# A change to a kernel

A Trainium2 kernel in Tile for eight cores. Each change is traced through the code before it is run; then its result is given, and at the end why.

## The inputs

From the reference program:

~~~python
D_MODEL = 2048
BATCH = 1
SEQ = 256
DEPTH = 1
GLA_WIDTH = D_MODEL // 2
ATT_WIDTH = D_MODEL - GLA_WIDTH
MIX_WIDTH = GLA_WIDTH + ATT_WIDTH
GLA_HEADS = 4
GLA_DV = GLA_WIDTH // GLA_HEADS
GLA_DK = GLA_DV // 2
GLA_QK = GLA_HEADS * GLA_DK
GLA_GATE_RANK = 16
GLA_GATE_TAU = 16.0
GLA_CHUNK = 64
ATT_HD = 128
ATT_HEADS = ATT_WIDTH // ATT_HD
DIL_CONFIGS = ((128, 1), (512, 4), (2048, 16))
ATT_BLOCK = 128
ROPE_THETA = 10000.0
D_FF = 5632
FFN_RESIDUAL_WEIGHT = 0.5
EPS = 1e-6
IN_SIZES = (GLA_QK, GLA_QK, GLA_WIDTH, GLA_GATE_RANK, GLA_WIDTH, ATT_WIDTH, ATT_WIDTH, ATT_WIDTH)
D_IN = sum(IN_SIZES)
kernel_name = "hymba_gla_dilated_macaron_layer"
_drawn_inputs = setup_float32
def setup_float32(seed: int = 0) -> dict:
    key = jax.random.key(0)
    ks = jax.random.split(key, 20)
    f32 = jnp.float32
    def w(k_, shape, fan_in):
        return jax.random.normal(k_, shape, f32) * (fan_in ** -0.5)
    def gain(k_, n):
        return 1.0 + 0.02 * jax.random.normal(k_, (DEPTH, n), f32)
    return {
        "x": jax.random.normal(ks[0], (BATCH, SEQ, D_MODEL), f32),
        "ffn1_norm": gain(ks[1], D_MODEL),
        "ffn1_w_gate": w(ks[2], (DEPTH, D_MODEL, D_FF), D_MODEL),
        "ffn1_w_up": w(ks[3], (DEPTH, D_MODEL, D_FF), D_MODEL),
        "ffn1_w_down": w(ks[4], (DEPTH, D_FF, D_MODEL), D_FF),
        "mix_norm": gain(ks[5], D_MODEL),
        "w_in": w(ks[6], (DEPTH, D_MODEL, D_IN), D_MODEL),
        "gla_gate_up": w(ks[7], (DEPTH, GLA_GATE_RANK, GLA_QK), GLA_GATE_RANK),
        "gla_gate_bias": 0.1 * jax.random.normal(ks[8], (DEPTH, GLA_QK), f32),
        "gla_out_norm": gain(ks[9], GLA_DV),
        "att_q_norm": gain(ks[10], ATT_HD),
        "att_k_norm": gain(ks[11], ATT_HD),
        "w_out": w(ks[12], (DEPTH, MIX_WIDTH, D_MODEL), MIX_WIDTH),
        "ffn2_norm": gain(ks[13], D_MODEL),
        "ffn2_w_gate": w(ks[14], (DEPTH, D_MODEL, D_FF), D_MODEL),
        "ffn2_w_up": w(ks[15], (DEPTH, D_MODEL, D_FF), D_MODEL),
        "ffn2_w_down": w(ks[16], (DEPTH, D_FF, D_MODEL), D_FF),
    }
def setup_float32(seed=0):
    import zlib
    import numpy as np
    out = dict(_drawn_inputs(seed))
    spreads = {}
    factors = {'ffn1_norm': 5.268,
     'mix_norm': 3.346,
     'gla_gate_bias': 3.629,
     'gla_out_norm': 7.094,
     'att_q_norm': 8.0,
     'att_k_norm': 8.0,
     'ffn2_norm': 7.601}
    for name, (base, spread) in spreads.items():
        noise = np.random.default_rng([zlib.crc32(name.encode()), seed]).standard_normal(out[name].shape)
        drawn = base * np.exp(spread * noise) if base else spread * noise
        out[name] = __import__('jax').numpy.asarray(drawn.astype(out[name].dtype))
    for name, factor in factors.items():
        out[name] = (out[name] * factor).astype(out[name].dtype)
    return out
def setup_inputs():
    return {k: jnp.asarray(v).astype(jnp.bfloat16) for k, v in setup_float32(0).items()}
~~~

## The kernel

This version passes the check below. Parts that the changes do not touch are left out, as marked.

~~~python
import math
import numpy as np
import ml_dtypes
import concourse.bass as bass
from concourse import mybir
BF = mybir.dt.bfloat16
F32 = mybir.dt.float32
AF = mybir.ActivationFunctionType
ALU = mybir.AluOpType
AX = mybir.AxisListType
ET = mybir.EngineType
G = [list(range(8))]
C8 = ("core_a", "core_b", "hbm")
EPS = 1e-6
NEG = -1.0e30
T = 128
def input_shard_spec():
    return {
        "ffn1_w_gate": (None, None, C8),
        "ffn1_w_up": (None, None, C8),
        "ffn1_w_down": (None, C8, None),
        "ffn2_w_gate": (None, None, C8),
        "ffn2_w_up": (None, None, C8),
        "ffn2_w_down": (None, None, C8),
        "w_out": (None, None, C8),
        "mix_norm": (None, C8),
        "ffn2_norm": (None, C8),
    }
# ... lines 29 to 65 left out
def kernel(tc, ins, outs):
# ... lines 67 to 73 left out
    PE, V, A, P, S = nc.tensor, nc.vector, nc.scalar, nc.gpsimd, nc.sync
# ... lines 75 to 80 left out
    ):
        def bank(dt=F32):
            return pp.tile([128, 512 if dt == F32 else 1024], dt, tag="bank", name="bank")
        def psv(t, *shape):
            n = int(np.prod(shape))
            v = t[:, 0:n]
            if len(shape) == 2:
                v = v.rearrange("p (a b) -> p a b", a=shape[0])
            elif len(shape) == 3:
                v = v.rearrange("p (a b c) -> p a b c", a=shape[0], b=shape[1])
            return v
        b0 = [bp.tile([128, 2048], BF, name=f"b0_{h}") for h in range(2)]
        b1 = [bp.tile([128, 2048], BF, name=f"b1_{h}") for h in range(2)]
        ss2 = [bp.tile([128, T], F32, name=f"ss2_{h}") for h in range(2)]
        ss3 = [bp.tile([128, T], F32, name=f"ss3_{h}") for h in range(2)]
        wi = wp.tile([128, 16, 784], BF, name="wi")
# ... lines 97 to 105 left out
        fin = [t[:].rearrange("p (r j f) -> p r j f", j=2, r=8) for t in b1]
        xt = [tp.tile([128, 2048], BF, name=f"xt_{h}", tag="s4", bufs=6) for h in range(2)]
        ident = bp.tile([128, 128], BF, name="ident")
        vrow = bp.tile([128, 128], BF, name="vrow")
        vrow2 = bp.tile([128, 128], BF, name="vrow2")
        wgu = wp.tile([128, 16, 1472], BF, tag="wgu", name="wgu1")
        V.memset(ident[:], 1.0)
        V.memset(vrow[:], 0.0)
        P.affine_select(out=ident[:], in_=ident[:], pattern=[[-1, 128]], compare_op=ALU.is_equal, fill=0.0, base=0, channel_multiplier=1)
        A.dma_start(out=vrow[0:16, :], in_=ins["ffn1_norm"][0].rearrange("(k p) -> k p", p=128))
        wz = bp.tile([128, 512], BF, name="wz")
        V.memset(wz[:], 0.0)
        V.memset(vrow2[:], 0.0)
        def warm(n):
            b = bank()
            for i in range(n):
                PE.matmul(b[:], wz[:, 0:128], wz[:], start=i == 0, stop=i == n - 1)
        hist = []
        def after(ins_, dep):
            tc.add_manual_dep(ins_.ins, dep.ins.name, mybir.DependencyInfo(mybir.DependencyClass.Sync, mybir.DependencyReason.DATA), reason="behind a broadcast")
        hold = [None]
        def ld(o_, i_, pace=None):
            ins_ = S.dma_start(out=o_, in_=i_)
            if hold[0] is not None:
                after(ins_, hold[0])
                hold[0] = None
            if pace and len(hist) >= pace:
                tc.add_manual_dep(ins_.ins, hist[-pace].ins.name, mybir.DependencyInfo(mybir.DependencyClass.Sync, mybir.DependencyReason.DATA), reason="pace the queue")
            hist.append(ins_)
        def load_gu(w, gate, up, c, pace=None, n=2):
            gr, ur = (a[0].rearrange("(k p) n -> p k n", p=128) for a in (gate, up))
            ld(w[:, c : c + n, 0:704], gr[:, c : c + n, :], pace)
            ld(w[:, c : c + n, 768:1472], ur[:, c : c + n, :], pace)
        def gu_tails(w, c, n):
            P.tensor_copy(w[:, c : c + n, 704:768], w[:, c : c + n, 1408:1472])
        def load_x(c):
            for h in range(2):
                ld(xt[h][:, 512 * c : 512 * c + 512], x[0, h * T : (h + 1) * T, 512 * c : 512 * c + 512])
# ... lines 144 to 161 left out
        wd = wp.tile([128, 6, 2048], BF, tag="wd", name="wd1")
        P.memset(wd[64:128, 5, :], 0.0)
        xo = bp.tile([128, 2, 256], BF, name="xo")
        guw = bp.tile([128, 128], BF, name="guw")
# ... lines 166 to 183 left out
        bfc = bp.tile([128, 896], BF, name="bfc")
        ftc = bp.tile([128, 640], F32, name="ftc")
# ... lines 186 to 189 left out
        wo = wp.tile([128, 4, 2, 2, 256], BF, name="wo")
# ... lines 191 to 206 left out
        def load2(n):
            for _ in range(n):
                next(l2, None)
        epsc = bp.tile([128, 1], F32, name="epsc")
        P.memset(epsc[:], EPS)
        onec = bp.tile([128, 1], F32, name="onec")
        P.memset(onec[:], 1.0)
        ones_b = bp.tile([128, 128], BF, name="ones_b")
        P.memset(ones_b[:], 1.0)
        ones_hd = bp.tile([128, 128], BF, name="ones_hd")
        P.memset(ones_hd[:], 1.0 / 128)
        ones_dv = bp.tile([128, 128], BF, name="ones_dv")
        P.memset(ones_dv[:], 1.0 / 256)
        ones_f = bp.tile([128, 128], F32, name="ones_f")
        P.memset(ones_f[:], 1.0)
        inv_f = bp.tile([128, 128], F32, name="inv_f")
        P.memset(inv_f[:], 1.0 / (16 * 2048))
        hT = [bp.tile([128, 6, T], BF, name=f"hT_{h}") for h in range(2)]
        for h in range(2):
            P.memset(hT[h][64:128, 5, :], 0.0)
        epsm = bp.tile([128, 128], F32, name="epsm")
        P.memset(epsm[:], EPS / (16 * 2048))
        eps2 = bp.tile([128, 1], F32, name="eps2")
        P.memset(eps2[:], EPS * EPS)
        ropeC = bp.tile([128, 2, 256], F32, name="ropeC")
        ropeS = bp.tile([128, 2, 256], F32, name="ropeS")
        gf = bp.tile([128, 16], F32, name="gf")
        n2f, n3f = gf[:, 0:2], gf[:, 2:4]
        n1 = bp.tile([128, 16], F32, name="n1")
        kz = [bp.tile([128, 2, 128], BF, name=f"kz_{h}") for h in range(2)]
        for h in range(2):
            P.memset(kz[h][:], 0.0)
        def vec_cols(dst, rows):
            bt = bank(BF)
            PE.transpose(bt[:, 0:128], rows[:], ident[:])
            V.tensor_copy(dst[:], bt[:, 0:16])
        def rope_tables():
            V.tensor_scalar_mul(gf[:, 9:10], gf[:, 6:7], 128 ** -0.5)
            for i, c in ((0, 9), (1, 7)):
                V.tensor_scalar_mul(ropeC[:, i, :], cosT, gf[:, c : c + 1])
                V.tensor_scalar_mul(ropeS[:, i, :], sinT, gf[:, c : c + 1])
        cc_cm = tc.collective(replica_groups=G, shared_outs=shared, sems=28)
        with cc_cm as cc:
# ... lines 250 to 267 left out
            def send(dst, src, **kw):
                s = sems.pop()
                n = cc.remote_dma_broadcast_einops(dst, src, remote_sem=s, **kw)
                return lambda: cc.wait_inc(s, n, acquire=[dst])
            def a2a(dst, src):
                return send(dst, src, rearrange="R p S f -> S p R f")
            def ag(dst, src, pat="R p f -> S p R f"):
                return send(dst, src, repeat=pat)
            def rsqrt(dst, src, bias=None, scale=1.0):
                A.activation(dst, src, AF.Ln, bias=(epsc if bias is None else bias)[:, 0:1], scale=scale)
                A.activation(dst, dst, AF.Exp, scale=-0.5)
            xT = [tp.tile([128, 16, T], BF, name=f"xT_{h}", tag="s4", bufs=6) for h in range(2)]
            rb1 = [bp.tile([128, T], F32, name=f"rb1_{h}") for h in range(2)]
            rbh = [bp.tile([128, T], F32, name=f"rbh_{h}") for h in range(2)]
            def xpose(h, q):
                pt = bank(BF)
                pv = psv(pt, 4, T)
                for k in range(4):
                    kt = q * 4 + k
                    PE.transpose(pv[:, k, :], xt[h][:, kt * 128 : (kt + 1) * 128], ident[:])
                V.tensor_tensor(
                    out=xT[h][:, q * 4 : q * 4 + 4, :], in0=pv,
                    in1=n1[:, q * 4 : q * 4 + 4].unsqueeze(2).to_broadcast([128, 4, T]), op=ALU.mult,
                )
            ssx = bp.tile([128, 2], F32, name="ssx")
            def x_ss(h):
                junk = tp.tile([128, 2048], BF, name="junk", tag="s4", bufs=6)
                A.activation(junk[:], xt[h][:], AF.Square, accum_out=ssx[:, h : h + 1])
            dgs = [None, None]
            def x_rstd(h):
                rs = tp.tile([128, 1], F32, name="rs1", tag="c", bufs=8)
                rsqrt(rs[:], ssx[:, h : h + 1], scale=1.0 / 2048)
                dgs[h] = tp.tile([128, 128], F32, name="dg", tag="h", bufs=8)
                V.tensor_scalar_mul(dgs[h][:], ident[:], rs[:, 0:1])
            def x_rstd2():
                b = bank()
                for h in range(2):
                    PE.matmul(b[:, h * T : (h + 1) * T], ones_f[:], dgs[h][:], start=h == 0, stop=h == 1, skip_group_check=True)
                for h in range(2):
                    V.tensor_copy(rb1[h][:], b[:, h * T : (h + 1) * T])
                    V.tensor_scalar_mul(rbh[h][:], rb1[h][:], 0.5)
            def gu_banks():
                return [bank() for _ in range(3)]
            def gu_kt(w, xk, banks, kt):
                f, l = kt == 0, kt == 15
                b0, b1, b2 = banks
                for t in range(10):
                    if t < 4:
                        o_, c = b0[:, t * T : (t + 1) * T], t * 128
                    elif t < 8:
                        o_, c = b1[:, (t - 4) * T : (t - 3) * T], 768 + (t - 4) * 128
                    elif t == 8:
                        o_, c = b2[:, 0:T], 512
                    else:
                        o_, c = b2[:, 2 * T : 3 * T], 768 + 512
                    PE.matmul(o_, w[:, kt, c : c + 128], xk, start=f and t in (0, 4, 8), stop=l and t in (3, 7), skip_group_check=True)
            def gu_tail(w, xk, banks):
                for kt in range(16):
                    PE.matmul(banks[2][:, T : 2 * T], w[:, kt, 640:768], xk(kt), start=False, stop=kt == 15, skip_group_check=True)
            gsil = {}
            def gu_evac(banks, rb, h, part=(0, 1, 2), fin_=True):
                b0, b1, b2 = banks
                for i, (gsrc, usrc) in enumerate(
                    ((b0[:, 0 : 2 * T], b1[:, 0 : 2 * T]), (b0[:, 2 * T : 4 * T], b1[:, 2 * T : 4 * T]), (b2[:, 0 : 2 * T], None))
                ):
                    if i not in part:
                        continue
                    if (h, i) not in gsil:
                        g = tp.tile([128, 2, T], F32, name="gs", tag="f1", bufs=4)
                        V.tensor_tensor(out=g[:], in0=gsrc.rearrange("p (a t) -> p a t", a=2), in1=rb.unsqueeze(1).to_broadcast([128, 2, T]), op=ALU.mult)
                        s = gsil[h, i] = tp.tile([128, 2, T], F32, name="sg", tag="f1", bufs=4)
                        A.activation(s[:], g[:], AF.Silu)
                    if not fin_:
                        continue
                    s = gsil.pop((h, i))
                    if i < 2:
                        V.tensor_tensor(out=hT[h][:, 2 * i : 2 * i + 2, :], in0=s[:], in1=usrc.rearrange("p (a t) -> p a t", a=2), op=ALU.mult)
                    else:
                        V.tensor_tensor(out=hT[h][:, 4, :], in0=s[:, 0, :], in1=b2[:, 2 * T : 3 * T], op=ALU.mult)
                        V.tensor_tensor(out=hT[h][0:64, 5, :], in0=s[0:64, 1, :], in1=b2[64:128, T : 2 * T], op=ALU.mult)
# ... lines 348 to 377 left out
            xres = bp.tile([128, 2, 2, T], BF, name="xres")
            xrg = bp.tile([128, 2, 2, T], F32, name="xrg")
            x1 = [bp.tile([128, 2, T], F32, name=f"x1_{h}") for h in range(2)]
            def xres_t():
                pt = bank(BF)
                pv = psv(pt, 2, 2, T)
                for h in range(2):
                    for j in range(2):
                        PE.transpose(pv[:, h, j, :], xo[:, h, j * 128 : (j + 1) * 128], ident[:])
                V.tensor_copy(xres[:], pv)
            def xres_g():
                for j in range(2):
                    P.tensor_scalar_mul(xrg[:, :, j], xres[:, :, j], n2f[:, j : j + 1])
            def send_ss(sq, ssd):
                b = bank()
                for j in range(2):
                    PE.matmul(b[:, 0:T], ones_b[:], sq[:, j, :], start=j == 0, stop=j == 1)
                sr = tp.tile([16, T], F32, name="sr", tag="h", bufs=8)
                A.copy(sr[:], b[0:16, 0:T])
                return ag(ssd[:], sr[:], "R p f -> S (R p) f")
            def recv_norm(ssd, rn):
                b = bank()
                PE.matmul(b[:, 0:T], inv_f[:], ssd[:], start=True, stop=False, skip_group_check=True)
                PE.matmul(b[:, T : T + 1], ssd[:], inv_f[:, 0:1], start=False, stop=True, skip_group_check=True)
                rsqrt(rn[:], b[:, 0 : T + 1])
            s1b = [None, None]
            def sum1_pe(h):
                b = bank()
                bv = s1b[h] = psv(b, 2, T)
                for j in range(2):
                    for r in range(8):
                        PE.matmul(bv[:, j, :], ident[:], recv1[h][:, j, r, :], start=j == 0 and r == 0, stop=j == 1 and r == 7, skip_group_check=True)
            def sum1(h):
                t = tp.tile([128, 2, T], F32, name="t1", tag="f1", bufs=4)
                V.tensor_tensor(out=t[:], in0=s1b[h], in1=rbh[h][:].unsqueeze(1).to_broadcast([128, 2, T]), op=ALU.mult)
                pay = tp.tile([128, 2, T], BF, name="pay", tag="b5", bufs=6)
                for j in range(2):
                    V.scalar_tensor_tensor(out=pay[:, j], in0=t[:, j], scalar=n2f[:, j : j + 1], in1=xrg[:, h, j], op0=ALU.mult, op1=ALU.add)
                w = ag(xg2[h].rearrange("p r j t -> p r (j t)"), pay[:].rearrange("p j t -> p (j t)"))
                yield w
                V.tensor_tensor(out=x1[h][:], in0=t[:], in1=xres[:, h], op=ALU.add)
                sq = tp.tile([128, 2, T], BF, name="sq", tag="b5", bufs=6)
                A.activation(sq[:], x1[h][:], AF.Square)
                yield sq
            rn2 = [bp.tile([128, T + 1], F32, name=f"rn2_{h}") for h in range(2)]
            rn3 = [bp.tile([128, T + 1], F32, name=f"rn3_{h}") for h in range(2)]
            vt = [bp.tile([128, 256], BF, name=f"vt_{h}") for h in range(2)]
            glt = [bp.tile([128, 128], BF, name=f"glt_{h}") for h in range(2)]
            for h in range(2):
                P.memset(glt[h][:], 0.0)
            zb = [None, None]
            gates = [None, None]
            def win_d(h):
                b = db_[h] = bank()
                for kt in range(16):
                    xk = xg2[h][:, kt // 2, kt % 2, :]
                    PE.matmul(b[:, 0:272], xk, wi_d[:, kt, :], start=kt == 0, stop=kt == 15)
                    if kt % 4 == 3:
                        yield
            def win_d_evac(h):
                b = db_[h]
                A.activation(glt[h][:, 0:16], b[:, 256:272], AF.Copy, scale=rn2[h][:, T : T + 1])
                A.activation(vt[h][:], b[:, 0:256], AF.Copy, scale=rn2[h][:, T : T + 1])
            db_ = [None, None]
            eb = [None, None]
            def eps_mm(h):
                bq = eb[h] = bank()
                PE.matmul(psv(bq, 4, T), epsm[:], ss2[h][:].unsqueeze(1).to_broadcast([128, 4, T]), start=True, stop=False)
            def win_t(h):
                zb[h] = [bank(), bank()]
                for kt in range(16):
                    xk = xg2[h][:, kt // 2, kt % 2, :]
                    for t in range(4):
                        lw = wi_ab[:, kt, t, :] if t < 2 else wi_c[:, kt, (t - 2) * 128 : (t - 1) * 128]
                        PE.matmul(
                            zb[h][t // 2][:, (t % 2) * T : (t % 2 + 1) * T], lw, xk,
                            start=kt == 0 and t % 2 == 0, stop=kt == 15 and t % 2 == 1, skip_group_check=True,
                        )
                    if kt % 2 == 1:
                        yield
            def gate(h):
                bt = bank(BF)
                PE.transpose(bt[:, 0:T], glt[h][:], ident[:])
                glT = tp.tile([128, T], BF, name="glT", tag="q", bufs=10)
                V.tensor_copy(glT[:], bt[:, 0:T])
                yield
                bl = bank()
                PE.matmul(bl[:, 0:T], guw[:], glT[:], start=True, stop=True)
                a1 = tp.tile([128, T], F32, name="a1", tag="h", bufs=8)
                A.activation(a1[:], bl[:, 0:T], AF.Abs, bias=gf[:, 8:9])
                mn = tp.tile([128, T], F32, name="mn", tag="h", bufs=8)
                V.tensor_scalar(mn[:], bl[:, 0:T], gf[:, 8:9], 0.0, ALU.add, ALU.min)
                A.activation(a1[:], a1[:], AF.Exp, scale=-1.0)
                A.activation(a1[:], a1[:], AF.Ln, bias=onec[:, 0:1])
                yield
                V.tensor_tensor(out=mn[:], in0=mn[:], in1=a1[:], op=ALU.subtract)
                db = tp.tile([128, 3, 2, 64], F32, name="db", tag="f1", bufs=4)
                V.tensor_tensor_scan(out=db[:, 0].rearrange("p c t -> p (c t)"), data0=reset, data1=mn[:], initial=0.0, op0=ALU.mult, op1=ALU.add)
                V.tensor_tensor(out=db[:, 1], in0=db[:, 0], in1=db[:, 0, :, 31:32].to_broadcast([128, 2, 64]), op=ALU.subtract)
                V.tensor_tensor(out=db[:, 2], in0=db[:, 0, :, 63:64].to_broadcast([128, 2, 64]), in1=db[:, 0], op=ALU.subtract)
                yield
                EE = tp.tile([128, 2, 4, T], F32, name="EE", tag="s4", bufs=6)
                E, Er = EE[:, 0], EE[:, 1]
                A.activation(E[:, 0:3], db[:].rearrange("p a c t -> p a (c t)"), AF.Exp, scale=1.0 / 16)
                A.activation(E[:, 3], db[:, 1].rearrange("p c t -> p (c t)"), AF.Exp, scale=-1.0 / 16)
                dec = tp.tile([128, 2], F32, name="dec", tag="c", bufs=8)
                V.tensor_copy(dec[:], E[:, 0].rearrange("p (c t) -> p c t", c=2)[:, :, 63])
                rqs = rn2[h][:, 0:T]
                V.scalar_tensor_tensor(out=Er[:, 0:2], in0=E[:, 0:2], scalar=128 ** -0.5, in1=rqs.unsqueeze(1).to_broadcast([128, 2, T]), op0=ALU.mult, op1=ALU.mult)
                V.tensor_tensor(out=Er[:, 2:4], in0=E[:, 2:4], in1=rqs.unsqueeze(1).to_broadcast([128, 2, T]), op=ALU.mult)
                gates[h] = (Er, dec)
                yield
            qk = [bp.tile([128, 4, T], BF, name=f"qk_{h}") for h in range(2)]
            both = [bp.tile([128, 2, 2, T], BF, name=f"both_{h}") for h in range(2)]
            st_f = bp.tile([128, 256], F32, name="st_f")
            stb = [bp.tile([128, 256], BF, name=f"stb_{i}") for i in range(4)]
            mm = [{}, {}]
            def mix_a(h):
                d = mm[h]
                ts = slice(h * T, (h + 1) * T)
                Er, dec = gates[h]
                zt = tp.tile([128, 2, 4, T], F32, name="zt", tag="s4", bufs=6)
                zs = zt[:, 0]
                A.copy(zs[:, 0:2], psv(zb[h][0], 2, T))
                A.copy(zs[:, 2:4], psv(zb[h][1], 2, T))
                z4 = zs.rearrange("p (q n) t -> p q n t", q=2)
                sq = tp.tile([128, 4, T], BF, name="sqz", tag="b1", bufs=5)
                A.activation(sq[:], zs, AF.Square)
                t2 = zt[:, 1].rearrange("p (q n) t -> p q n t", q=2)
                for (o0, i0) in ((0, 64), (64, 0)):
                    V.tensor_tensor(
                        out=t2[o0 : o0 + 64], in0=z4[i0 : i0 + 64],
                        in1=ropeS[i0 : i0 + 64, :, ts].unsqueeze(2).to_broadcast([64, 2, 2, T]), op=ALU.mult,
                    )
                d["zt"], d["sq"], d["dec"] = zt, sq, dec
                P.tensor_tensor(out=kz[h][:, 0, 0:64], in0=zs[:, 1, 0:64], in1=Er[:, 2, 0:64], op=ALU.mult)
                if h == 0:
                    P.tensor_tensor(out=kz[h][:, 1, 64:128], in0=zs[:, 1, 64:128], in1=Er[:, 2, 64:128], op=ALU.mult)
                    P.tensor_scalar_mul(kz[h][:, 1, 0:64], kz[h][:, 0, 0:64], dec[:, 1:2])
                rz = d["rz"] = tp.tile([128, 2, T], F32, name="rz", tag="f1", bufs=4)
                P.tensor_tensor(out=rz[:], in0=zs[:, 2:4], in1=rn2[h][:, 0:T].unsqueeze(1).to_broadcast([128, 2, T]), op=ALU.mult)
                for nm, a, e in (("k2", 1, 3), ("q1", 0, 1), ("q3", 0, 0)):
                    d[nm] = tp.tile([128, T], BF, name=nm, tag="q", bufs=10)
                    P.tensor_tensor(out=d[nm][:], in0=zs[:, a], in1=Er[:, e], op=ALU.mult)
            def mix_a2(h):
                d = mm[h]
                ts = slice(h * T, (h + 1) * T)
                z4, t2 = (d["zt"][:, i].rearrange("p (q n) t -> p q n t", q=2) for i in range(2))
                tr = d["tr"] = tp.tile([128, 2, 4, T], F32, name="tr", tag="s4", bufs=6)
                t1 = tr[:, 0].rearrange("p (q n) t -> p q n t", q=2)
                V.tensor_tensor(out=t1, in0=z4, in1=ropeC[:, :, ts].unsqueeze(2).to_broadcast([128, 2, 2, T]), op=ALU.mult)
                V.tensor_tensor(out=t1, in0=t1, in1=t2, op=ALU.add)
            def mix_b(h):
                d = mm[h]
                bq = eb[h]
                PE.matmul(bq[:], ones_hd[:], d["sq"][:].rearrange("p a t -> p (a t)"), start=False, stop=True)
                tr = d["tr"]
                rsqrt(tr[:, 1], psv(bq, 4, T), bias=eps2)
                V.tensor_tensor(out=qk[h][:], in0=tr[:, 0], in1=tr[:, 1], op=ALU.mult)
            def mix_er(h):
                d = mm[h]
                er = d["er"] = tp.tile([128, 2, T], F32, name="er", tag="f1", bufs=4)
                A.activation(er[:], d["rz"][:], AF.Exp, scale=-1.0)
                yield
                A.activation(er[:], er[:], AF.Ln, bias=onec[:, 0:1])
                yield
                A.activation(er[:], er[:], AF.Exp, scale=-1.0)
                yield
                V.tensor_tensor(out=er[:], in0=er[:], in1=d["rz"][:], op=ALU.mult)
                yield
            def mix_c0(h):
                d = mm[h]
                nk = (h + 1) * T
                bs = bank()
                sv = psv(bs, 2, nk)
                for n in range(2):
                    PE.matmul(sv[:, n, :], ident[:], mhi[h], start=n == 0, stop=False, skip_group_check=True)
                    PE.matmul(sv[:, n, :], ident[:], mlo[h], start=False, stop=False, skip_group_check=True)
                d["sv"] = sv
            def mix_c(h):
                d = mm[h]
                sv = d["sv"]
                nk = (h + 1) * T
                for n in range(2):
                    for kb in range(h + 1):
                        PE.matmul(sv[:, n, kb * T : (kb + 1) * T], qk[h][:, n, :], qk[kb][:, 2 + n, :], start=False, stop=n == 1 and kb == h, skip_group_check=True)
                m = tp.tile([128, 2], F32, name="m", tag="c", bufs=8)
                V.tensor_reduce(out=m[:], in_=sv, axis=AX.X, op=ALU.max, negate=True)
                p = tp.tile([128, 2, nk], BF, name=f"p{h}", tag="b1", bufs=5)
                l = tp.tile([128, 2], F32, name="l", tag="c", bufs=8)
                for n in range(2):
                    A.activation(p[:, n, :], sv[:, n, :], AF.Exp, bias=m[:, n : n + 1], accum_out=l[:, n : n + 1])
                d["p"], d["l"] = p, l
            def mix_d(h):
                d = mm[h]
                bk = bank(BF)
                n = 2 - h
                for c in range(n):
                    PE.transpose(bk[:, c * T : (c + 1) * T], kz[h][:, c, :], ident[:])
                kk = d["kk"] = tp.tile([128, 2, T], BF, name="kk", tag="b1", bufs=5)
                A.copy(kk[:, 0:n], psv(bk, n, T))
            def mix_d2(h):
                d = mm[h]
                bg = bank()
                PE.matmul(bg[:, 0:T], d["k2"][:], d["q1"][:], start=True, stop=True)
                aT = d["aT"] = tp.tile([128, T], BF, name="aT", tag="q", bufs=10)
                V.tensor_tensor(out=aT[:], in0=bg[:, 0:T], in1=gmask, op=ALU.mult)
            def mix_u(h):
                d = mm[h]
                bu = bank()
                PE.matmul(bu[:, 0:256], d["kk"][:, 0, :], vt[h][:], start=True, stop=True)
                if h == 0:
                    bv = d["bv"] = bank()
                    PE.matmul(bv[:, 0:256], d["kk"][:, 1, :], vt[h][:], start=True, stop=True)
                    V.tensor_copy(stb[1][:], bu[:, 0:256])
                    V.tensor_copy(stb[2][:], bv[:, 0:256])
                else:
                    V.scalar_tensor_tensor(out=stb[3][:], in0=st_f[:], scalar=d["dec"][:, 0:1], in1=bu[:, 0:256], op0=ALU.mult, op1=ALU.add)
            def mix_e(h):
                d = mm[h]
                nk = (h + 1) * T
                V.reciprocal(d["l"][:], d["l"][:])
                pc = d["pc"] = tp.tile([128, 2, nk], BF, name=f"pc{h}", tag="b1", bufs=5)
                for n in range(2):
                    V.tensor_scalar_mul(pc[:, n, :], d["p"][:, n, :], d["l"][:, n : n + 1])
            def mix_f(h):
                d = mm[h]
                bp_ = bank(BF)
                ptv = psv(bp_, 2, h + 1, T)
                for n in range(2):
                    for kb in range(h + 1):
                        PE.transpose(ptv[:, n, kb, :], d["pc"][:, n, kb * T : (kb + 1) * T], ident[:])
                pT = d["pT"] = tp.tile([128, 2, h + 1, T], BF, name=f"pT{h}", tag="b1", bufs=5)
                V.tensor_copy(pT[:], ptv)
            def mix_g(h):
                d = mm[h]
                bo = bank()
                ov = d["ov"] = psv(bo, 2, T)
                for dv in range(2):
                    ds_ = slice(dv * 128, dv * 128 + 128)
                    PE.matmul(ov[:, dv, :], vt[h][:, ds_], d["aT"][:], start=dv == 0, stop=False, skip_group_check=True)
                    for c in range(2):
                        i = 2 * h + c
                        if i:
                            PE.matmul(ov[:, dv, c * 64 : c * 64 + 64], stb[i][:, ds_], d["q3"][:, c * 64 : c * 64 + 64], start=False, stop=dv == 1 and c == 1, skip_group_check=True)
                so = d["so"] = tp.tile([128, 2, T], BF, name="so", tag="b5", bufs=6)
                A.activation(so[:], ov, AF.Square)
            def mix_og(h):
                d = mm[h]
                og = d["og"] = tp.tile([128, 2, T], F32, name="og", tag="f1", bufs=4)
                for dv in range(2):
                    V.scalar_tensor_tensor(out=og[:, dv], in0=d["ov"][:, dv], scalar=gf[:, 4 + dv : 5 + dv], in1=d["er"][:, dv], op0=ALU.mult, op1=ALU.mult)
            def mix_ro(h):
                d = mm[h]
                br = bank()
                for dv in range(2):
                    PE.matmul(br[:, 0:T], ones_dv[:], d["so"][:, dv, :], start=dv == 0, stop=dv == 1)
                ro = d["ro"] = tp.tile([128, T], F32, name="ro", tag="h", bufs=8)
                rsqrt(ro[:], br[:, 0:T])
            def mix_h(h):
                d = mm[h]
                ba = bank()
                av = psv(ba, 2, T)
                for n in range(2):
                    for kb in range(h + 1):
                        PE.matmul(av[:, n, :], vt[kb][:, n * 128 : n * 128 + 128], d["pT"][:, n, kb, :], start=n == 0 and kb == 0, stop=n == 1 and kb == h, skip_group_check=True)
                V.tensor_tensor(out=both[h][:, 1], in0=d["og"][:], in1=d["ro"][:].unsqueeze(1).to_broadcast([128, 2, T]), op=ALU.mult)
                A.copy(both[h][:, 0], av)
                pay = tp.tile([128, 1, 2, T], BF, name="paym", tag="b5", bufs=6)
                hold[0] = V.tensor_copy(pay[:], both[h][:, bass.ds(vpar, 1)])
                load2((4, 15)[h])
                mixw[h] = ag(mixT[h].rearrange("p r j t -> p r (j t)"), pay[:].rearrange("p o j t -> p (o j t)"))
            mixw = [None, None]
            x2 = [bp.tile([128, 2, T], F32, name=f"x2_{h}") for h in range(2)]
            x2w = [None, None]
            x1g = [bp.tile([128, 2, T], F32, name=f"x1g_{h}") for h in range(2)]
            def pre_x2(h):
                V.tensor_tensor(out=x1g[h][:], in0=x1[h][:], in1=n3f.unsqueeze(2).to_broadcast([128, 2, T]), op=ALU.mult)
            def wout(h):
                b = bank()
                bv = psv(b, 2, T)
                for kt in range(16):
                    for j in range(2):
                        PE.matmul(bv[:, j, :], wo[:, kt // 4, (kt // 2) % 2, kt % 2, j * 128 : (j + 1) * 128], mixT[h][:, kt // 2, kt % 2, :], start=kt == 0 and j == 0, stop=kt == 15 and j == 1, skip_group_check=True)
                pay = tp.tile([128, 2, T], BF, name="pay", tag="b5", bufs=6)
                for j in range(2):
                    hold[0] = V.scalar_tensor_tensor(out=pay[:, j], in0=bv[:, j], scalar=n3f[:, j : j + 1], in1=x1g[h][:, j], op0=ALU.mult, op1=ALU.add)
                if h == 0:
                    load2(6)
                hold[0] = None
                w = ag(xg3[h].rearrange("p r j t -> p r (j t)"), pay[:].rearrange("p j t -> p (j t)"))
                V.tensor_tensor(out=x2[h][:], in0=x1[h][:], in1=bv, op=ALU.add)
                sq = tp.tile([128, 2, T], BF, name="sq", tag="b5", bufs=6)
                A.activation(sq[:], x2[h][:], AF.Square)
                return sq, w
            rh3 = [bp.tile([128, 1], F32, name=f"rh3_{h}") for h in range(2)]
            x2t = [bp.tile([128, 256], F32, name=f"x2t_{h}") for h in range(2)]
            def x2tok(h):
                xb = tp.tile([128, 2, T], BF, name="x2b", tag="b5", bufs=6)
                V.tensor_copy(xb[:], x2[h][:])
                bt = bank(BF)
                for j in range(2):
                    PE.transpose(bt[:, j * 128 : (j + 1) * 128], xb[:, j, :], ident[:])
                V.tensor_copy(x2t[h][:], bt[:, 0:256])
            def send_h(h):
                return [ag(hall[h][:, c].rearrange("p r t n -> p r (t n)"), hT[h][:, 2 * c : 2 * c + 2, :].rearrange("p t n -> p (t n)")) for c in range(3)]
            def down2(h, j):
                b = bank()
                for c in range(3):
                    for r in range(8):
                        for t in range(2):
                            PE.matmul(
                                b[:, 0:128], hall[h][:, c, r, t, :], wd2[:, r, 2 * c + t, j * 128 : (j + 1) * 128],
                                start=c == 0 and r == 0 and t == 0, stop=c == 2 and r == 7 and t == 1,
                            )
                y = tp.tile([128, 128], BF, name="y", tag="q", bufs=10)
                V.scalar_tensor_tensor(out=y[:], in0=b[:, 0:128], scalar=rh3[h][:, 0:1], in1=x2t[h][:, j * 128 : (j + 1) * 128], op0=ALU.mult, op1=ALU.add)
                return ag(fin[h][:, :, j, :], y[:])
            def store(h):
                S.dma_start(out=out[0, h * T : (h + 1) * T, :], in_=b1[h][:])
            def run(g):
                for _ in g:
                    pass
            def weave(main, side, n=1):
                i = 0
                for _ in main:
                    i += 1
                    if i % n == 0:
                        next(side, None)
            def waits(*ws):
                for w in ws:
                    w()
# ... lines 710 to 714 left out
            def xk1(h):
                return lambda kt: xT[h][:, kt, :]
            nb = [0]
            def bkt(n):
                for _ in range(n):
                    gu_kt(wgu, xT[1][:, nb[0], :], bk_b, nb[0])
                    nb[0] += 1
# ... lines 722 to 743 left out
            snd = [tp.tile([128, 2, 8, T], BF, name="snd", tag="s4", bufs=6) for _ in range(2)]
# ... lines 745 to 759 left out
            next(d)
            waits(*wa)
            sum1_pe(0)
            wx0, sq0 = sum1(0)
# ... lines 764 to 771 left out
            pre_x2(0)
            waits(wx0, ws0)
            recv_norm(ss2[0], rn2[0])
            run(win_d(0))
            win_d_evac(0)
            waits(*wb)
            sum1_pe(1)
            wt = win_t(0)
            g0 = gate(0)
            next(g0)
            s1 = sum1(1)
            wx1 = next(s1)
            next(wt)
            next(g0)
            sq1 = next(s1)
            next(wt)
            next(g0)
            next(wt)
            ws1 = send_ss(sq1, ss2[1])
            next(wt)
            next(wt)
            run(wt)
            load2(8)
            next(g0)
            mix_a(0)
            mix_a2(0)
            eps_mm(0)
            mix_c0(0)
            waits(wx1)
            wdd = win_d(1)
            next(wdd)
            mix_b(0)
            next(wdd)
            mix_d(0)
            mix_er0 = mix_er(0)
            next(mix_er0)
            next(mix_er0)
            next(mix_er0)
            next(wdd)
            mix_c(0)
            run(mix_er0)
            mix_u(0)
            mix_d2(0)
            run(wdd)
            waits(ws1)
            recv_norm(ss2[1], rn2[1])
            wt = win_t(1)
            mix_g(0)
            mix_e(0)
            next(wt)
            mix_f(0)
            mix_og(0)
            next(wt)
            mix_ro(0)
            mix_h(0)
            win_d_evac(1)
            g1 = gate(1)
            next(wt)
            next(g1)
            next(wt)
            next(g1)
            next(wt)
            next(g1)
            next(wt)
            next(g1)
            run(wt)
            waits(mixw[0])
            sqx0, wx0 = wout(0)
            mix_a(1)
            V.tensor_copy(st_f[:], mm[0]["bv"][:, 0:256])
            mix_a2(1)
            eps_mm(1)
            pre_x2(1)
            mix_c0(1)
            ws0 = send_ss(sqx0, ss3[0])
            mix_b(1)
            mix_er1 = mix_er(1)
            bk_a, bk_b = gu_banks(), gu_banks()
            def xk3(h):
                return lambda kt: xg3[h][:, kt // 2, kt % 2, :]
            waits(wx0, ws0)
            def side():
                mix_d(1)
                mix_u(1)
                next(mix_er1)
                yield
                mix_d2(1)
                next(mix_er1)
                mix_c(1)
                yield
                run(mix_er1)
                mix_g(1)
                yield
                recv_norm(ss3[0], rn3[0])
                mix_e(1)
                yield
                mix_f(1)
                mix_og(1)
                mix_ro(1)
                yield
                mix_h(1)
                waits(mixw[1])
                yield
                for c in range(0, 16, 4):
                    gu_tails(wgu2, c, 4)
                x2tok(0)
                yield
            sd = side()
            for kt in range(16):
                gu_kt(wgu2, xk3(0)(kt), bk_a, kt)
                if kt >= 1:
                    next(sd, None)
            run(sd)
            gu_tail(wgu2, xk3(0), bk_a)
            sqx1, wx1 = wout(1)
            waits(wx1)
            A.preload_act_table_set("silu_and_others")
            V.tensor_scalar_mul(rh3[0][:], rn3[0][:, T : T + 1], 0.5)
            gu_evac(bk_a, rn3[0][:, 0:T], 0)
            wh0 = send_h(0)
            ws1 = send_ss(sqx1, ss3[1])
            waits(*wh0)
            waits(ws1)
            f00 = down2(0, 0)
            for kt in range(16):
                gu_kt(wgu2, xk3(1)(kt), bk_b, kt)
                if kt == 4:
                    x2tok(1)
                    A.preload_act_table_set("natural_log_exp_and_others")
                    recv_norm(ss3[1], rn3[1])
                    A.preload_act_table_set("silu_and_others")
                    V.tensor_scalar_mul(rh3[1][:], rn3[1][:, T : T + 1], 0.5)
            gu_tail(wgu2, xk3(1), bk_b)
            gu_evac(bk_b, rn3[1][:, 0:T], 1)
            wh1 = send_h(1)
            f01 = down2(0, 1)
            waits(*wh1)
            waits(f00, f01)
            store(0)
            f10 = down2(1, 0)
            f11 = down2(1, 1)
            waits(f10, f11)
            store(1)
~~~

## The check

Each version is built for the chip and then run in the instruction-level simulator with its race detector on. The run must end, and the outputs must be finite and agree with the reference within bounds. A version can fail by a data race, a semaphore race, a deadlock, NaN or inf, wrong values, a read of memory that it has not written, or a refusal by the build. The simulator fills memory that was never written with NaN and refuses most reads of bytes that still belong to an earlier tile. Tile gives a tile its slot at its first write; tiles of one tag take their slots in the order in which the code first writes them, while other ready work may be reordered; a deadlock over slots is found when the kernel is built. The race detector takes semaphore waits and drains, with what follows from them, as order. Queue order serves between TensorE's matmuls and transposes, except in the row-tile case below; on another engine it does not order a compute instruction's write after an earlier compute instruction's read, whatever the distance. It also counts as data races, when nothing orders them, two engines on one PSUM bank and 32-partition quadrant, reads included; two matmuls from different row tiles of one tiling mode into one bank and quadrant; and two Pool instructions in which different Q7 cores both read or both write the same 16 partitions, the cores being counted from each operand's start partition. A wait on an engine's compute instruction covers its earlier compute instructions. Most reads of SBUF or PSUM bytes last written under another tensor's name are refused, padding included.

## Change 1, to the kernel above

~~~diff
--- before.py
+++ after.py
@@ -224,7 +224,7 @@
         hT = [bp.tile([128, 6, T], BF, name=f"hT_{h}") for h in range(2)]
         for h in range(2):
             P.memset(hT[h][64:128, 5, :], 0.0)
-        epsm = bp.tile([128, 128], F32, name="epsm")
+        epsm = bp.tile([128, 128], BF, name="epsm")
         P.memset(epsm[:], EPS / (16 * 2048))
         eps2 = bp.tile([128, 1], F32, name="eps2")
         P.memset(eps2[:], EPS * EPS)
@@ -432,17 +432,22 @@
                 for kt in range(16):
                     xk = xg2[h][:, kt // 2, kt % 2, :]
                     PE.matmul(b[:, 0:272], xk, wi_d[:, kt, :], start=kt == 0, stop=kt == 15)
-                    if kt % 4 == 3:
+                    if kt % 2 == 1:
                         yield
             def win_d_evac(h):
                 b = db_[h]
                 A.activation(glt[h][:, 0:16], b[:, 256:272], AF.Copy, scale=rn2[h][:, T : T + 1])
-                A.activation(vt[h][:], b[:, 0:256], AF.Copy, scale=rn2[h][:, T : T + 1])
+            def win_d_evac_v(h):
+                A.activation(vt[h][:], db_[h][:, 0:256], AF.Copy, scale=rn2[h][:, T : T + 1])
             db_ = [None, None]
             eb = [None, None]
+            ssb = [None, None]
+            def eps_cast(h):
+                ssb[h] = tp.tile([128, T], BF, name="ssb", tag="q", bufs=10)
+                P.tensor_copy(ssb[h][:], ss2[h][:])
             def eps_mm(h):
                 bq = eb[h] = bank()
-                PE.matmul(psv(bq, 4, T), epsm[:], ss2[h][:].unsqueeze(1).to_broadcast([128, 4, T]), start=True, stop=False)
+                PE.matmul(psv(bq, 4, T), epsm[:], ssb[h][:].unsqueeze(1).to_broadcast([128, 4, T]), start=True, stop=False)
             def win_t(h):
                 zb[h] = [bank(), bank()]
                 for kt in range(16):
@@ -453,8 +458,7 @@
                             zb[h][t // 2][:, (t % 2) * T : (t % 2 + 1) * T], lw, xk,
                             start=kt == 0 and t % 2 == 0, stop=kt == 15 and t % 2 == 1, skip_group_check=True,
                         )
-                    if kt % 2 == 1:
-                        yield
+                    yield
             def gate(h):
                 bt = bank(BF)
                 PE.transpose(bt[:, 0:T], glt[h][:], ident[:])
@@ -498,8 +502,11 @@
                 Er, dec = gates[h]
                 zt = tp.tile([128, 2, 4, T], F32, name="zt", tag="s4", bufs=6)
                 zs = zt[:, 0]
+                tr = d["tr"] = tp.tile([128, 2, 4, T], F32, name="tr", tag="s4", bufs=6)
+                A.copy(zs[:, 2:4], psv(zb[h][1], 2, T))
+                V.tensor_tensor(out=tr[:, 0, 0:2], in0=psv(zb[h][0], 2, T), in1=ropeC[:, 0, ts].unsqueeze(1).to_broadcast([128, 2, T]), op=ALU.mult)
                 A.copy(zs[:, 0:2], psv(zb[h][0], 2, T))
-                A.copy(zs[:, 2:4], psv(zb[h][1], 2, T))
+                V.tensor_tensor(out=tr[:, 0, 2:4], in0=psv(zb[h][1], 2, T), in1=ropeC[:, 1, ts].unsqueeze(1).to_broadcast([128, 2, T]), op=ALU.mult)
                 z4 = zs.rearrange("p (q n) t -> p q n t", q=2)
                 sq = tp.tile([128, 4, T], BF, name="sqz", tag="b1", bufs=5)
                 A.activation(sq[:], zs, AF.Square)
@@ -509,6 +516,7 @@
                         out=t2[o0 : o0 + 64], in0=z4[i0 : i0 + 64],
                         in1=ropeS[i0 : i0 + 64, :, ts].unsqueeze(2).to_broadcast([64, 2, 2, T]), op=ALU.mult,
                     )
+                V.tensor_tensor(out=tr[:, 0], in0=tr[:, 0], in1=zt[:, 1], op=ALU.add)
                 d["zt"], d["sq"], d["dec"] = zt, sq, dec
                 P.tensor_tensor(out=kz[h][:, 0, 0:64], in0=zs[:, 1, 0:64], in1=Er[:, 2, 0:64], op=ALU.mult)
                 if h == 0:
@@ -519,20 +527,13 @@
                 for nm, a, e in (("k2", 1, 3), ("q1", 0, 1), ("q3", 0, 0)):
                     d[nm] = tp.tile([128, T], BF, name=nm, tag="q", bufs=10)
                     P.tensor_tensor(out=d[nm][:], in0=zs[:, a], in1=Er[:, e], op=ALU.mult)
-            def mix_a2(h):
-                d = mm[h]
-                ts = slice(h * T, (h + 1) * T)
-                z4, t2 = (d["zt"][:, i].rearrange("p (q n) t -> p q n t", q=2) for i in range(2))
-                tr = d["tr"] = tp.tile([128, 2, 4, T], F32, name="tr", tag="s4", bufs=6)
-                t1 = tr[:, 0].rearrange("p (q n) t -> p q n t", q=2)
-                V.tensor_tensor(out=t1, in0=z4, in1=ropeC[:, :, ts].unsqueeze(2).to_broadcast([128, 2, 2, T]), op=ALU.mult)
-                V.tensor_tensor(out=t1, in0=t1, in1=t2, op=ALU.add)
             def mix_b(h):
                 d = mm[h]
                 bq = eb[h]
                 PE.matmul(bq[:], ones_hd[:], d["sq"][:].rearrange("p a t -> p (a t)"), start=False, stop=True)
-                tr = d["tr"]
-                rsqrt(tr[:, 1], psv(bq, 4, T), bias=eps2)
+                rsqrt(d["tr"][:, 1], psv(bq, 4, T), bias=eps2)
+            def mix_b2(h):
+                tr = mm[h]["tr"]
                 V.tensor_tensor(out=qk[h][:], in0=tr[:, 0], in1=tr[:, 1], op=ALU.mult)
             def mix_er(h):
                 d = mm[h]
@@ -561,6 +562,10 @@
                 for n in range(2):
                     for kb in range(h + 1):
                         PE.matmul(sv[:, n, kb * T : (kb + 1) * T], qk[h][:, n, :], qk[kb][:, 2 + n, :], start=False, stop=n == 1 and kb == h, skip_group_check=True)
+            def mix_c2(h):
+                d = mm[h]
+                sv = d["sv"]
+                nk = (h + 1) * T
                 m = tp.tile([128, 2], F32, name="m", tag="c", bufs=8)
                 V.tensor_reduce(out=m[:], in_=sv, axis=AX.X, op=ALU.max, negate=True)
                 p = tp.tile([128, 2, nk], BF, name=f"p{h}", tag="b1", bufs=5)
@@ -575,7 +580,7 @@
                 for c in range(n):
                     PE.transpose(bk[:, c * T : (c + 1) * T], kz[h][:, c, :], ident[:])
                 kk = d["kk"] = tp.tile([128, 2, T], BF, name="kk", tag="b1", bufs=5)
-                A.copy(kk[:, 0:n], psv(bk, n, T))
+                V.tensor_copy(kk[:, 0:n], psv(bk, n, T))
             def mix_d2(h):
                 d = mm[h]
                 bg = bank()
@@ -584,15 +589,21 @@
                 V.tensor_tensor(out=aT[:], in0=bg[:, 0:T], in1=gmask, op=ALU.mult)
             def mix_u(h):
                 d = mm[h]
-                bu = bank()
+                bu = d["bu"] = bank()
                 PE.matmul(bu[:, 0:256], d["kk"][:, 0, :], vt[h][:], start=True, stop=True)
                 if h == 0:
                     bv = d["bv"] = bank()
                     PE.matmul(bv[:, 0:256], d["kk"][:, 1, :], vt[h][:], start=True, stop=True)
-                    V.tensor_copy(stb[1][:], bu[:, 0:256])
-                    V.tensor_copy(stb[2][:], bv[:, 0:256])
+            def mix_s(h):
+                d = mm[h]
+                if h == 0:
+                    V.tensor_copy(stb[1][:], d["bu"][:, 0:256])
+                    yield
+                    V.tensor_copy(stb[2][:], d["bv"][:, 0:256])
+                    yield
                 else:
-                    V.scalar_tensor_tensor(out=stb[3][:], in0=st_f[:], scalar=d["dec"][:, 0:1], in1=bu[:, 0:256], op0=ALU.mult, op1=ALU.add)
+                    V.scalar_tensor_tensor(out=stb[3][:], in0=st_f[:], scalar=d["dec"][:, 0:1], in1=d["bu"][:, 0:256], op0=ALU.mult, op1=ALU.add)
+                    yield
             def mix_e(h):
                 d = mm[h]
                 nk = (h + 1) * T
@@ -777,133 +788,139 @@
             waits(*wb)
             sum1_pe(1)
             wt = win_t(0)
+            def nx(g, n=1):
+                for _ in range(n):
+                    next(g, None)
             g0 = gate(0)
             next(g0)
             s1 = sum1(1)
             wx1 = next(s1)
-            next(wt)
+            nx(wt, 2)
             next(g0)
+            win_d_evac_v(0)
+            eps_cast(0)
             sq1 = next(s1)
-            next(wt)
+            nx(wt, 2)
             next(g0)
-            next(wt)
+            nx(wt, 2)
             ws1 = send_ss(sq1, ss2[1])
-            next(wt)
-            next(wt)
+            next(g0)
             run(wt)
             load2(8)
-            next(g0)
+            eps_mm(0)
             mix_a(0)
-            mix_a2(0)
-            eps_mm(0)
             mix_c0(0)
             waits(wx1)
             wdd = win_d(1)
-            next(wdd)
+            nx(wdd, 3)
             mix_b(0)
-            next(wdd)
             mix_d(0)
-            mix_er0 = mix_er(0)
-            next(mix_er0)
-            next(mix_er0)
-            next(mix_er0)
-            next(wdd)
+            mix_b2(0)
+            nx(wdd, 3)
+            mix_u(0)
+            mix_s0 = mix_s(0)
+            next(mix_s0)
+            er0 = mix_er(0)
+            nx(er0, 3)
             mix_c(0)
-            run(mix_er0)
-            mix_u(0)
+            mix_c2(0)
             mix_d2(0)
             run(wdd)
             waits(ws1)
             recv_norm(ss2[1], rn2[1])
+            win_d_evac(1)
             wt = win_t(1)
+            next(mix_s0)
+            nx(er0)
+            nx(wt, 2)
             mix_g(0)
             mix_e(0)
-            next(wt)
+            nx(wt, 2)
+            mix_ro(0)
             mix_f(0)
+            nx(wt, 2)
             mix_og(0)
-            next(wt)
-            mix_ro(0)
             mix_h(0)
-            win_d_evac(1)
+            win_d_evac_v(1)
             g1 = gate(1)
-            next(wt)
             next(g1)
-            next(wt)
+            nx(wt, 2)
             next(g1)
-            next(wt)
+            eps_cast(1)
+            nx(wt, 2)
             next(g1)
-            next(wt)
+            nx(wt, 2)
             next(g1)
             run(wt)
+            V.tensor_copy(st_f[:], mm[0]["bv"][:, 0:256])
+            eps_mm(1)
+            mix_c0(1)
+            mix_a(1)
             waits(mixw[0])
             sqx0, wx0 = wout(0)
-            mix_a(1)
-            V.tensor_copy(st_f[:], mm[0]["bv"][:, 0:256])
-            mix_a2(1)
-            eps_mm(1)
+            mix_b(1)
+            mix_d(1)
+            ws0 = send_ss(sqx0, ss3[0])
+            mix_b2(1)
+            mix_u(1)
+            run(mix_s(1))
+            er1 = mix_er(1)
+            nx(er1, 3)
+            mix_c(1)
+            mix_c2(1)
+            mix_d2(1)
+            nx(er1)
+            mix_g(1)
             pre_x2(1)
-            mix_c0(1)
-            ws0 = send_ss(sqx0, ss3[0])
-            mix_b(1)
-            mix_er1 = mix_er(1)
-            bk_a, bk_b = gu_banks(), gu_banks()
+            warm(3)
+            bk_a = gu_banks()
             def xk3(h):
                 return lambda kt: xg3[h][:, kt // 2, kt % 2, :]
-            waits(wx0, ws0)
+            waits(wx0)
             def side():
-                mix_d(1)
-                mix_u(1)
-                next(mix_er1)
-                yield
-                mix_d2(1)
-                next(mix_er1)
-                mix_c(1)
-                yield
-                run(mix_er1)
-                mix_g(1)
-                yield
-                recv_norm(ss3[0], rn3[0])
                 mix_e(1)
+                mix_ro(1)
                 yield
                 mix_f(1)
                 mix_og(1)
-                mix_ro(1)
                 yield
                 mix_h(1)
-                waits(mixw[1])
-                yield
                 for c in range(0, 16, 4):
                     gu_tails(wgu2, c, 4)
-                x2tok(0)
+                yield
+                yield
+                waits(ws0)
+                recv_norm(ss3[0], rn3[0])
+                V.tensor_scalar_mul(rh3[0][:], rn3[0][:, T : T + 1], 0.5)
                 yield
             sd = side()
             for kt in range(16):
                 gu_kt(wgu2, xk3(0)(kt), bk_a, kt)
-                if kt >= 1:
-                    next(sd, None)
-            run(sd)
+                next(sd, None)
+                if kt == 8:
+                    waits(mixw[1])
+                    sqx1, wx1 = wout(1)
+                if kt == 10:
+                    ws1 = send_ss(sqx1, ss3[1])
             gu_tail(wgu2, xk3(0), bk_a)
-            sqx1, wx1 = wout(1)
-            waits(wx1)
+            waits(wx1, ws1)
+            recv_norm(ss3[1], rn3[1])
             A.preload_act_table_set("silu_and_others")
-            V.tensor_scalar_mul(rh3[0][:], rn3[0][:, T : T + 1], 0.5)
             gu_evac(bk_a, rn3[0][:, 0:T], 0)
             wh0 = send_h(0)
-            ws1 = send_ss(sqx1, ss3[1])
-            waits(*wh0)
-            waits(ws1)
-            f00 = down2(0, 0)
+            V.tensor_scalar_mul(rh3[1][:], rn3[1][:, T : T + 1], 0.5)
+            bk_b = gu_banks()
             for kt in range(16):
                 gu_kt(wgu2, xk3(1)(kt), bk_b, kt)
-                if kt == 4:
+                if kt == 6:
+                    x2tok(0)
+                if kt == 10:
                     x2tok(1)
-                    A.preload_act_table_set("natural_log_exp_and_others")
-                    recv_norm(ss3[1], rn3[1])
-                    A.preload_act_table_set("silu_and_others")
-                    V.tensor_scalar_mul(rh3[1][:], rn3[1][:, T : T + 1], 0.5)
             gu_tail(wgu2, xk3(1), bk_b)
             gu_evac(bk_b, rn3[1][:, 0:T], 1)
             wh1 = send_h(1)
+            waits(*wh0)
+            f00 = down2(0, 0)
             f01 = down2(0, 1)
             waits(*wh1)
             waits(f00, f01)
~~~

### Trace

1. Hunks in order.
 - `epsm` becomes BF, filled by `P.memset`.
 - `win_d` yields every second kt, so 8 yields.
 - `win_d_evac` is split: `glt` first, `vt` in `win_d_evac_v`, both from bank `db_[h]`.
 - New `eps_cast`: `ssb` in tag q (10 slots); `eps_mm` reads it.
 - `win_t` yields 16 times.
 - `mix_a` takes over `mix_a2`: `tr` (tag s4), with VectorE reading banks `zb[h]`.
 - `mix_b` loses its multiply to `mix_b2`; `mix_c` loses its softmax to `mix_c2`.
 - `mix_d` evacuates on VectorE.
 - `mix_u` loses its `stb` writes to generator `mix_s`.
 - The main sequence is reordered: `wout(1)`, `send_ss`, `recv_norm`, `x2tok` and `down2(0, 0)` move, `warm(3)` is added, and `bk_b` is taken later.

2. `epsm` and `ssb`. Both matmul operands are now bf16 and the output bank is fp32. EPS/32768 is about 3e-11, well inside bf16's exponent range; rounding moves an eps-sized term by under one percent. `ssb` is [128, T] BF, 256 bytes, like its neighbours in tag q, while `epsm` shrinks by 256 bytes, so there is no space growth. Pool touches SBUF only, which the Trainium skill requires. Is `ss2` received before the cast? `eps_cast(0)` follows `waits(wx0, ws0)`, and `eps_cast(1)` follows `waits(ws1)`; each wait carries `acquire=[dst]`, so the Pool read has that wait as its producer.

3. Generators. `gate` has four yields; g0 gets four `next` calls, the last before `mix_a(0)` reads `gates[0]`. g1 also gets four before `mix_a(1)`. `mix_er`: `nx(er0, 3)` does Exp, Ln, Exp, and the later `nx(er0)` does the multiply, ahead of `mix_og(0)`. er1 matches: 3 then 1, ahead of `mix_og(1)`. wt for half 0 takes 6 trips and then `run`; for half 1, six pairs make 12, then `run`. wdd takes 3, 3 and the rest. All reach kt=15, where `stop` is set, before the evacuations.

4. `vt`. `win_d_evac_v(0)` precedes `mix_u(0)`, `mix_g(0)` and `mix_h(0)`. `win_d_evac_v(1)` comes after `mix_h(0)`. Does anything before it read `vt[1]`? `mix_h(0)` loops `kb in range(1)`, so only `vt[0]`; the first reader of `vt[1]` is `mix_u(1)`, later.

5. `mix_a`. ScalarE copies `zb[h][1]` while VectorE multiplies `zb[h][0]`, then they swap. Can two engines meet on one bank? The skill's PSUM page makes read against read a collision too. The tiles are separate banks, and same-bank accesses of two engines within one tensor are serialized by Tile, so copy and multiply on each bank get an order. Each VectorE instruction has one PSUM input. Rope indices: old `z4` had q outermost, so zs 0:2 met `ropeC[:, 0]` and 2:4 met `ropeC[:, 1]`; the new lines agree. `zt[:, 1]` is fully written by the two 64-partition loops before `tr[:, 0] + zt[:, 1]`, and in each loop both inputs start at i0.

6. `mix_b` and `mix_b2`. The bank opens with `start=True` over all 512 columns in `eps_mm` and closes in `mix_b`; matmuls between target other tiles, hence other banks, so no bits of it are cleared. `tr[:, 1]` is written by ScalarE and read in `mix_b2`, ahead of `mix_c`. `mix_c2` follows `mix_c` in both halves.

7. `stb`. `next(mix_s0)` writes `stb[1]`, the second writes `stb[2]`; `mix_g(0)` needs i=1 only. `st_f` is copied from `bv` before `run(mix_s(1))`, which writes `stb[3]`; `mix_g(1)` reads 2 and 3 afterwards. Every reader has its writer.

8. PSUM slots. The count is in lines left out; the passing kernel's `gu_banks` use needs at least six. Half 0: `db_[0]`, `s1b[1]`, gate's transpose bank (released by the `glT` copy), two `zb`, then `bl`: about five live. Densest stretch: `bv`, `db_[1]`, two `zb[1]`, `bo`, plus one of `br`, `bp_`, `ba` at a time: six, seven if two overlap. Must any of these wait for a tile released only after it in code order? `br`, `bp_` and `ba` are each evacuated by their own function, so even with six slots they pass one at a time. Later: `zb[1]` two, `eb[1]`, `sv`, then `wout(0)`: five. In the first gu loop: three `bk_a`, `bo`, one or two short ones. `bk_b` is first written after `gu_evac(bk_a)`. No cycle forms.

9. SBUF tags. s4 (6 slots): EE, zt, tr per half; EE ends in `mix_a`, tr in `mix_b2`, all ahead of the next half's zt and tr in code. f1 (4): db, rz, er, og; rz ends at the `er` multiply, er at `mix_og`. b1 (5): sqz, kk, p, pc, pT; sqz0 ends in `mix_b(0)` before sqz1. q (10): ssb adds one per half, ended by `eps_mm`. b5 (6): so, paym, pay, sq, each closed by a send or matmul shortly after. Each needed release lies earlier in code order.

10. First gu loop by hand. kt=0: `mix_e`, `mix_ro`; `so` comes from the earlier `mix_g(1)`. kt=1: `mix_f`, `mix_og`. kt=2: `mix_h(1)` with `load2(15)`, then `gu_tails`. kt=3 is empty. kt=4: `waits(ws0)`, `recv_norm`, `rh3[0]`. kt=5 ends the generator, so dropping `run(sd)` loses nothing. kt=8: `waits(mixw[1])`, `wout(1)`, with `x1g[1]` made by the earlier `pre_x2(1)`. kt=10: `send_ss`. Loads: `load2` keeps its 8, 4, 6, 15 order, and 15 now comes earlier relative to `gu_kt`, so no weight is read sooner after its load than before. `loads2` is left out.

11. Remote writes. Each send still pops its own semaphore and the number of sends is unchanged; every handle is waited once before its destination is read: ws0 at kt=4, wx1 and ws1 before the second loop, wh0 before `down2(0, 0)`, wh1 before `down2(1, 0)`. Could a peer's write overtake a local read in a shared buffer? The views are in lines left out except `fin` in `b1`. `send_h(0)` still follows `waits(wx1, ws1)`, as the old one followed wx1, so all cores have passed their half-1 mixing. `down2(0, ·)` follows wh0, whose payload needs each core's `gu_kt` and `gu_tail` over `xg3[0]`. `wout(1)` follows `mixw[1]`, which needs `win_t(1)` and `win_d(1)` on every core. The chain holds.

12. Tail. `x2tok(0)` at kt=6 and `x2tok(1)` at kt=10 precede `down2`; `rh3[1]` is set before `down2(1, ·)`. The Silu preload comes after the last `recv_norm`, and nothing later uses Ln or Exp. `warm(3)` writes a bank nobody reads, from the zeroed `wz`.

13. Weighing. No fault followed from any step. The riskiest new access is VectorE's read of `zb[h][0]` and `zb[h][1]` beside ScalarE's copies; it is closed by Tile's same-bank ordering within a tensor. What remains is unseen aliasing of receive buffers, whose waits are kept. The forecast is that the version passes.

Verdict before the run: it passes the check (chance of passing: 87 in 100).

### Result

The version passed the check.

## Why change 1 passed

A near version failed with a data race:

~~~text
concourse.bass_interp.WorkerRaceCondition: Worker process crashed during simulation: 1 (exit code 1), 2 (exit code 1), 3 (exit code 1), 4 (exit code 1), 5 (exit code 1), 7 (exit code 1), 8 (exit code 1)
Worker 1 raised bass_rust.RaceCondition: Multi-core race on b1_0_110: prior op issued by core 0, current op issued by core 0 (detected on core 0)
WRITE(b1_0_110) without proper synchronization with prior op WRITE(b1_0_110) that updates collective_7_88 to 2, but this WRITE only waited on collective_7_88 >= 0.
[cut]
~~~

From that version to this one:

~~~diff
--- before.py
+++ after.py
@@ -923,5 +923,4 @@
             f00 = down2(0, 0)
             f01 = down2(0, 1)
-            f00 = down2(0, 0)
             waits(*wh1)
             waits(f00, f01)
~~~

The moved final sends are an easy place to break this version. `down2(h, j)` ends in `ag(fin[h][:, :, j, :], y[:])`, which pushes into `b1` on all cores, and each call pops a semaphore of its own. The change takes `f00 = down2(0, 0)` from before the second `gu_kt` loop and puts it after `waits(*wh0)`, beside `f01`. It stays right because each pair (h, j) is sent once, and `waits(f00, f01)` and `waits(f10, f11)` announce all four counts before `store` reads.

In the near version a second `f00 = down2(0, 0)` follows `f01`. Both j=0 sends write the same columns of `b1[0]`, on different semaphores, and rebinding `f00` drops the first handle. Even that handle, called after both sends, could not order them: a `wait_inc` here executes nothing by itself and makes this core's later accesses of its acquired buffer wait. The message matches: a WRITE of `b1_0_110` against a prior WRITE that updates `collective_7_88` to 2, with only `>= 0` waited; one sender adds 2. The pair is the two j=0 sends: the second is the only line that differs from the passing version, and `f01` writes the other columns. The deciding rule, that a second send's write of the same columns must be synchronized with the earlier send's write, comes from the message.

On a chip. No chip run of this version is shown, and a pass in the simulator leaves that open.

The trace in hindsight. The forecast was right. Step 11 decided it: "the number of sends is unchanged" and each handle waited once. The same step leaves out a link where it argues "`send_h(0)` still follows `waits(wx1, ws1)`" and "so all cores have passed their half-1 mixing": those waits make later accesses of `xg3[1]` and `ss3[1]` wait, and the send comes behind `ws1` because `recv_norm(ss3[1], rn3[1])` reads `ss3[1]` and its Ln and Exp stand ahead of the Silu for `hT[0]` in ScalarE's order. Step 8's "needs at least six" does not come from the second FFN: there `bk_b` is first written after `gu_evac(bk_a, ...)`, and a slot comes at first write, so three at once. Step 10's "no weight is read sooner after its load than before" does not hold for `gu_tails`: it now comes at kt=2, where it came at kt=7 before; Tile orders the copy behind any load that it reads. The build settles the doubt on slots, and the run settles the one on receive buffers in the simulator only. Steps 8, 10 and 11 leaned on left-out lines.

To carry over. When a change moves a remote send, check that the old call is gone: two sends into the same destination columns race when nothing orders the later one behind the earlier one's write on the receiving cores, and rebinding the handle drops the first send's wait.
